# A change to a kernel

A Trainium2 kernel in raw Bass. Each change is traced through the code before it is run; then its result is given, and at the end why.

## The inputs

From the reference program:

~~~python
D_MODEL = 1024
BATCH = 1
SEQ = 1024
DEPTH = 2
N_A = DEPTH // 2
N_B = DEPTH - N_A
RET_HEADS = 4
RET_QK_DIM = D_MODEL // RET_HEADS
RET_V_DIM = 2 * D_MODEL // RET_HEADS
RET_CHUNK = 128
ROPE_BASE = 10000.0
RET_IN_WIDTH = 2 * RET_HEADS * RET_QK_DIM + 2 * RET_HEADS * RET_V_DIM
FOX_HEADS = 16
FOX_HEAD_DIM = D_MODEL // FOX_HEADS
Q_BLOCK = 128
FORGET_BIAS_CENTER = 2.0
D_FF = 4 * D_MODEL
EPS = 1e-6
MAX_POS_OFFSET = 4096
kernel_name = "yoco_retention_forgetting_attention_adaln"
_drawn_inputs = setup_inputs
def setup_inputs(seed: int = 0) -> dict:
    key = jax.random.key(seed)
    ks = jax.random.split(key, 24)
    f32 = jnp.float32
    D = D_MODEL
    def w(k, shape, fan_in, s=1.0):
        return jax.random.normal(k, shape, f32) * (s * fan_in ** -0.5)
    def gain(k, shape):
        return 1.0 + 0.02 * jax.random.normal(k, shape, f32)
    x = jax.random.normal(ks[0], (BATCH, SEQ, D), f32)
    c = jax.random.normal(ks[1], (BATCH, D), f32)
    offset = jax.random.randint(ks[2], (BATCH, 1), 0, MAX_POS_OFFSET, dtype=jnp.int32)
    positions = offset + jnp.arange(SEQ, dtype=jnp.int32)[None, :]
    return {
        "x": x,
        "c": c,
        "positions": positions,
        "norm_mix_gain": gain(ks[3], (DEPTH, D)),
        "norm_mlp_gain": gain(ks[4], (DEPTH, D)),
        "w_ada": w(ks[5], (DEPTH, D, 6 * D), D, 0.5),
        "b_ada": 0.02 * jax.random.normal(ks[6], (DEPTH, 6 * D), f32),
        "w_mlp_in": w(ks[7], (DEPTH, D, D_FF), D),
        "w_mlp_out": w(ks[8], (DEPTH, D_FF, D), D_FF),
        "ret_w_in": w(ks[9], (N_A, D, RET_IN_WIDTH), D),
        "ret_norm_gain": gain(ks[10], (N_A, RET_HEADS, RET_V_DIM)),
        "ret_w_out": w(ks[11], (N_A, RET_HEADS * RET_V_DIM, D), RET_HEADS * RET_V_DIM),
        "kv_norm_gain": gain(ks[12], (D,)),
        "kv_w_ada": w(ks[13], (D, 2 * D), D, 0.5),
        "kv_b_ada": 0.02 * jax.random.normal(ks[14], (2 * D,), f32),
        "kv_w": w(ks[15], (D, 2 * D + FOX_HEADS), D),
        "forget_bias": FORGET_BIAS_CENTER + 0.1 * jax.random.normal(ks[16], (FOX_HEADS,), f32),
        "k_norm_gain": gain(ks[17], (FOX_HEAD_DIM,)),
        "fox_w_in": w(ks[18], (N_B, D, 2 * D), D),
        "q_norm_gain": gain(ks[19], (N_B, FOX_HEAD_DIM)),
        "fox_w_out": w(ks[20], (N_B, D, D), D),
    }
def setup_inputs(seed=0):
    import zlib
    import numpy as np
    out = dict(_drawn_inputs(seed))
    spreads = {}
    factors = {'norm_mix_gain': 7.494,
     'norm_mlp_gain': 4.746,
     'ret_norm_gain': 8.0,
     'kv_norm_gain': 31.413,
     'kv_b_ada': 8.0,
     'forget_bias': 8.0,
     'k_norm_gain': 32.922,
     'q_norm_gain': 32.906}
    for name, (base, spread) in spreads.items():
        noise = np.random.default_rng([zlib.crc32(name.encode()), seed]).standard_normal(out[name].shape)
        drawn = base * np.exp(spread * noise) if base else spread * noise
        out[name] = __import__('jax').numpy.asarray(drawn.astype(out[name].dtype))
    for name, factor in factors.items():
        out[name] = (out[name] * factor).astype(out[name].dtype)
    return out
~~~

## The kernel

This version passes the check below. Parts that the changes do not touch are left out, as marked.

~~~python
from contextlib import ExitStack
import numpy as np
import concourse.bass as bass
from concourse import mybir
ALU = mybir.AluOpType
ACT = mybir.ActivationFunctionType
AX = mybir.AxisListType
F32 = mybir.dt.float32
F32R = mybir.dt.float32r
BF16 = mybir.dt.bfloat16
I32 = mybir.dt.int32
P = 128
D = 1024
S = 1024
KT = D // P
HALF = 512
# ... lines 17 to 41 left out
class Tally:
    def __init__(self, sem):
        self.sem, self.n, self.run = sem, 0, 0
    def add(self, ins):
# ... lines 46 to 56 left out
        self.run = 0
def build(nc, x, vec_a, vec_b, forget_bias, positions, w_ada, kv_w_ada, w_mlp_in, w_mlp_out, ret_w_in,
          ret_w_out, kv_w, fox_w_in, fox_w_out, ret_decay, out):
    with ExitStack() as ctx:
        def sem(name):
            return ctx.enter_context(nc.semaphore(name))
        def sb(name, shape, dt=F32):
            return ctx.enter_context(nc.sbuf_tensor(name, shape, dt))
        def region(nbytes, *layouts):
            base, sets = nc.sbuf_base, []
            for layout in layouts:
                with ExitStack() as scope:
                    sets.append([scope.enter_context(nc.sbuf_tensor(n, s, d)) for n, s, d in layout])
                    assert nc.sbuf_base - base <= nbytes + 64, (layout[0][0], nc.sbuf_base - base)
# ... lines 71 to 84 stand in the diff
            32 * 1024,
            [("z_hi", [P, 4, S], F32R), ("z_lo", [P, 4, S], F32R)],
            [("stage", [P, 6, S], F32), ("cosT", [P, S], F32), ("sinT", [P, S], F32)],
            [("under_stage", [P, 6, S], F32), ("wf_hi", [P, KT, P], F32R), ("wf_lo", [P, KT, P], F32R)],
            [("above_first", [P, 6, S], F32), ("q2_first", [P, S], F32R), ("k2_first", [P, S], F32R)])
        w_raw = sb("w_raw", [P, 2, 2048])
        w_hi = sb("w_hi", [P, 2, 2048], F32R)
        w_lo = sb("w_lo", [P, 2, 2048], F32R)
        (misc,), (q1_first, k1_first) = region(
            20 * 1024, [("misc", [P, 5, S], F32)], [("q1_first", [P, S], F32R), ("k1_first", [P, S], F32R)])
        low_tiles = sb("low_tiles", [P, 2, S])
        ident = sb("ident", [P, P])
        mean_all = sb("mean_all", [P, P])
        mean_head = sb("mean_head", [P, P])
# ... lines 99 to 104 stand in the diff
        c_act = sb("c_act", [P, KT])
        mod = sb("mod", [P, 5, KT])
        gain_now = sb("gain_now", [P, VT])
        neg_max = sb("neg_max", [P, 8])
        max_split = sb("max_split", [P, 16])
        x_sums = sb("x_sums", [P, 8])
        f_bias = sb("f_bias", [FOX_HEADS, 1])
        rstd = low_tiles[:, 0, :]
        rows_a, rows_b = low_tiles[0:112, 1, 0:P], low_tiles[0:67, 1, P:2 * P]
        wf_raw = low_tiles[:, 1, 2 * P:3 * P].rearrange("p (k n) -> p k n", n=FOX_HEADS)
        relu_out = misc[:, 2:4, :]
        sq_out = misc[:, 0:2, :]
        ada_raw = misc[:, 0:2, :]
        ada_acc = misc[:, 2, :]
# ... lines 119 to 122 left out
        y_acc = misc[:, 4, HALF:S]
        probs = misc[:, 0:4, :].rearrange("p a (b n) -> p (a b) n", n=HALF)
# ... lines 125 to 153 left out
        qk_s = scratch("qk_s", (16, P, S))
        g_s = scratch("g_s", (16, P, S))
        v_s = scratch("v_s", (S, 2 * D))
        fk_hi_s, fk_lo_s = scratch("fk_hi_s", (8, P, S)), scratch("fk_lo_s", (8, P, S))
        fq_hi_s, fq_lo_s = scratch("fq_hi_s", (8, P, S)), scratch("fq_lo_s", (8, P, S))
        og_s = scratch("og_s", (8, P, S))
        fv_s = scratch("fv_s", (S, D))
        gate_k_s, gate_q_s = scratch("gate_k_s", (FOX_HEADS, 6, S)), scratch("gate_q_s", (FOX_HEADS, 4, S))
# ... lines 162 to 187 left out
        ysq_added, yvar_full, yvar_ready, yrstd_done = (
            sem("ysq_added"), sem("yvar_full"), sem("yvar_ready"), sem("yrstd_done"))
        wf_hi_done, wf_lo_done, wf_zero = sem("wf_hi_done"), sem("wf_lo_done"), sem("wf_zero")
        f_exp, f_abs, f_ln, f_cum, f_saved = sem("f_exp"), sem("f_abs"), sem("f_ln"), sem("f_cum"), sem("f_saved")
        f_hi_done, f_lo_done = sem("f_hi_done"), sem("f_lo_done")
        qk_hi_done, qk_lo_done = sem("qk_hi_done"), sem("qk_lo_done")
        qk_hi_saved = [sem(f"qk_hi_saved{i}") for i in range(2)]
        fox_qk_loaded = [sem(f"fox_qk_loaded{i}") for i in range(3)]
        fox_v_loaded = [sem(f"fox_v_loaded{i}") for i in range(2)]
        first_qk_loaded, first_v_loaded, first_ones_set, second_qk_loaded = (
            sem("first_qk_loaded"), sem("first_v_loaded"), sem("first_ones_set"), sem("second_qk_loaded"))
        og_loaded = sem("og_loaded")
        s_full, s_read, max_split_done, max_loaded = (
# ... lines 201 to 207 stand in the diff
        NB = len(blocks)
        fox_blocks = [(hf, b, max(P * b, HALF * hf), HALF * (hf + 1) - max(P * b, HALF * hf))
# ... lines 210 to 215 stand in the diff
            return tuple(t[:, h % 3, :] for t in (q1, k1, q2, k2))
        def head_parts(h):
            def head(src):
                return src[h // 2, h % 2 * 64:h % 2 * 64 + 64, :]
            a1, b1, a2, b2 = (t.bitcast(F32) for t in fox_tiles(h))
            return ((a1[0:64], head(fq_lo_s)), (a1[64:128], head(fq_hi_s)), (b1[0:64], head(fk_hi_s)),
                    (b1[64:128], head(fk_lo_s)), (a2[64:68], gate_q_s[h]), (b2[64:70], gate_k_s[h]),
                    (a2[0:64], head(fq_hi_s)), (b2[0:64], head(fk_hi_s)))
        def score_pair(h, t):
            return pair[(h * 9 + t) % 2 + (2 if h == 0 else 0)]
        def probs_slot(e):
            return 4 + e % 4 if e < NF else e % 8
        def probs_before(e):
            return e - 4 if e < NF + 4 else e - 8
# ... lines 230 to 247 left out
        def _(sp):
# ... lines 249 to 251 left out
            def load_pair(p, slot, src, first=False):
                if not first:
                    sp.wait_ge(lo_done, p - 1)
                dst = w_raw[:, slot, :].rearrange("p (k m) -> p k m", k=src.shape[1])
                sp.dma_start(dst, src).then_inc(w_loaded[slot], 16)
# ... lines 257 to 288 left out
            for i, (w_a, col_a) in enumerate([(w_ada[1], 3072), (w_ada[1], 4096), (w_ada[1], 5120), (kv_w_ada, 0)]):
# ... lines 290 to 295 left out
            def mlp_loads(base, layer):
                with sp.Fori(0, 8) as s:
                    for j in range(2):
                        load_pair(s * 4 + (base + j), j, in_pair(w_mlp_in[layer], s * 512 + 256 * j))
                    for j in range(2):
                        load_pair(s * 4 + (base + 2 + j), j, out_pair(w_mlp_out[layer], s * 512, j))
# ... lines 302 to 312 left out
            def save_max(h):
                sp.wait_ge(s_read, h * 9 + 9)
# ... lines 315 to 317 left out
            for g in range(2):
                for j in range(2):
                    load_pair(g * 2 + (W_FOX + j), j, out_pair(fox_w_out, g * 512, j))
                for h in range(9) if g == 0 else range(9, FOX_HEADS):
                    save_max(h)
                    if h == 0:
                        sp.wait_ge(a_full, A_MLP1)
                        for dst, src in head_parts(1)[:4]:
                            sp.dma_start(dst, src).then_inc(second_qk_loaded, 16)
            mlp_loads(W_MLP1, 1)
            for t in range(8):
# ... lines 329 to 332 left out
                sp.dma_start(out[t * P:(t + 1) * P, :], out_stage[:, t, :]).then_inc(out_done, 16)
            sp.wait_ge(out_done, 16 * 8)
        @block.gpsimd
        def _(pool):
            nc.gpsimd.memset(ident[:], 0.0).then_inc(const_step, 1)
            nc.gpsimd.memset(ident_b[:], 0.0).then_inc(const_step, 1)
            nc.gpsimd.memset(mask_b[:], 0.0).then_inc(const_step, 1)
            pool.wait_ge(const_step, 3)
            for m in (ident, ident_b):
                nc.gpsimd.affine_select(out=m[:], in_=m[:], compare_op=ALU.not_equal, fill=1.0, base=0,
                                        pattern=[[-1, P]], channel_multiplier=1).then_inc(const_ready, 1)
            nc.gpsimd.affine_select(out=mask_b[:], in_=mask_b[:], compare_op=ALU.is_ge, fill=MASK, base=0,
                                    pattern=[[-1, P]], channel_multiplier=1).then_inc(const_ready, 1)
            pool.dma_start(misc[:, 3, :].bitcast(I32), positions.partition_broadcast(P))\
# ... lines 347 to 352 stand in the diff
            def spill(slot, dst, waited, value):
                wait_run(waited, value)
                pool.dma_start(dst, stage[:, slot, :]).then_inc(stage_dma[slot], 16)
            def spill_v(dst, unit, a_base, order):
                for n in range(4):
                    slot = T_SLOT + n % 2
                    wait_run(a_free, unit * 8 + (a_base + 2 * n + 2))
                    rows = dst[order[2 * n] * P:(order[2 * n] + 2) * P, bass.ds(unit * HALF, HALF)]
                    pool.dma_start(rows.rearrange("(b p) n -> p b n", p=P),
                                   stage[:, slot, :].rearrange("p (b n) -> p b n", n=HALF))\
                        .then_inc(stage_dma[slot], 16)
            def sum_squares(a):
                for hf in range(2):
                    squares_before, sums_before = 16 * a - 8 + 8 * hf, 10 * (a - 1) + 5 * hf
                    for k in range(1, 6):
# ... lines 368 to 371 left out
                        nc.gpsimd.tensor_tensor(rstd[:, half(hf)], before, squared[:, k % 2, half(hf)], ALU.add)\
# ... lines 373 to 388 left out
            def load_head(h):
                def tokens(src, first, hf):
                    return src[bass.ds(first, 2), :, hf * HALF:(hf + 1) * HALF].rearrange("a p n -> p a n")
                for hf in range(2):
                    cols = slice(hf * HALF, (hf + 1) * HALF)
                    pool.dma_start(rq[:, :, cols], tokens(qk_s, h * 2, hf)).then_inc(ret_loaded[hf], 16)
                    pool.dma_start(rk[:, :, cols], tokens(qk_s, h * 2 + 8, hf)).then_inc(ret_loaded[hf], 16)
                    pool.dma_start(rdec[:, cols], ret_decay[bass.ds(h, 1), :, cols].rearrange("a p n -> p (a n)"))\
                        .then_inc(ret_loaded[hf], 16)
                    rows = v_s[cols, bass.ds(h * RET_DV, RET_DV)].rearrange("(b p) n -> p b n", p=P)
                    pool.dma_start(rv[:, 4 * hf:4 * hf + 4, :], rows).then_inc(ret_loaded[hf], 16)
            def load_gate(h):
                pool.dma_start(rg[:], g_s[bass.ds(h * VT, VT)].rearrange("a p n -> p a n"))\
# ... lines 402 to 425 left out
            for dst, at, row in ((gate_k_s, 0, f_hi_row), (gate_k_s, 1, f_lo_row), (gate_k_s, 2, plus_row),
# ... lines 427 to 429 left out
                pool.dma_start(dst[:, at, :], row).then_inc(f_saved, 16)
            spill_heads(fq_hi_s, fq_lo_s, 8)
            def load_qk(h, done, first=0):
                for dst, src in head_parts(h)[first:]:
                    pool.dma_start(dst, src).then_inc(done, 16)
            def load_v(h):
                at = h % 2 * 64
                rows = fv_s.rearrange("(b p) n -> p b n", p=P)[:, :, h * 64:h * 64 + 64]
                dst, done = (fv_first, first_v_loaded) if h == 0 else (fv[:, h % 2], fox_v_loaded[h % 2])
                pool.dma_start(dst[:, :, at:at + 64], rows).then_inc(done, 16)
            def load_og(pr):
                pool.dma_start(fog[:], og_s[pr]).then_inc(og_loaded, 16)
# ... lines 442 to 464 left out
            for h in range(FOX_HEADS):
                if h and h + 3 < FOX_HEADS:
                    wait_run(st_full, h * NF + NF)
                    load_qk(h + 3, fox_qk_loaded[h % 3])
                if h and h + 2 < FOX_HEADS:
                    wait_run(pv_done, h * NF + NF)
# ... lines 471 to 476 left out
        def _(act):
# ... lines 478 to 490 left out
            def root(n, src, dst, scale):
                act.wait_ge(stat_full, n)
                nc.scalar.activation(dst, src, ACT.Ln, scale=scale, bias=EPS).then_inc(var_ready, 1)
                act.wait_ge(var_ready, n)
                nc.scalar.activation(dst, dst, ACT.Exp, scale=-0.5).then_inc(rstd_done, 1)
            def half_root(a, hf):
                root(2 * a + hf, stat_ps(a, hf), rstd[:, half(hf)], 1.0)
            def h_high(b, pos):
                hf, k = h_item(b, pos)
                act.wait_ge(xn_ready, 16 * b + pos + 1)
                nc.scalar.activation(h_hi[:, k, half(hf)], h_temp(b, pos), ACT.Identity,
# ... lines 502 to 524 left out
            for t in range(8):
# ... lines 526 to 528 left out
                nc.scalar.activation(squared[:, t % 2, :], xin[t], ACT.Square, accum_out=x_sums[:, t:t + 1])\
# ... lines 530 to 537 left out
            nc.scalar.activation(cosT[:], cosT[:], ACT.Sin, scale=-1.0, bias=float(np.pi / 2)).then_inc(trig_done, 1)
# ... lines 539 to 547 left out
            def v_trip(i, w_base, a_base, t_base, stage_free, order, after=None):
# ... lines 549 to 551 left out
                for n, t in enumerate(order):
# ... lines 553 to 563 left out
            def ret_head(h):
                def y_out(hf):
# ... lines 566 to 581 left out
                    nc.scalar.activation(rstd_ret, bank[7], ACT.Ln, scale=float(D // RET_DV), bias=EPS)\
                      .then_inc(yvar_ready, 1)
                    act.wait_ge(yvar_ready, h * 2 + (hf + 1))
                    nc.scalar.activation(rstd_ret, rstd_ret, ACT.Exp, scale=-0.5).then_inc(yrstd_done, 1)
# ... lines 586 to 617 left out
            def head_norm_phase(trips, w_base, a_base, slot_base, u_base):
# ... lines 619 to 625 left out
                def head_root(i, j):
# ... lines 627 to 630 left out
                    nc.scalar.activation(t, t, ACT.Exp, scale=-0.5).then_inc(hrstd_done, 1)
# ... lines 632 to 673 left out
            nc.scalar.activation(misc[0:FOX_HEADS, 1, :], misc[0:FOX_HEADS, 1, :], ACT.Exp, scale=-1.0)\
# ... lines 675 to 685 left out
            def exps(h, n):
                e, w = h * NF + n, fox_blocks[n][3]
                act.wait_ge(st_full, e + 1)
                if probs_before(e) >= 0:
                    act.wait_ge(pv_done, probs_before(e) + 1)
                nc.scalar.activation(probs[:, probs_slot(e), 0:w], bank[4 + e % 2][:, 0:w], ACT.Exp).then_inc(exp_done, 1)
            def inverse_sum(h, n):
                sums = slice(64 - 64 * (h % 2), 128 - 64 * (h % 2))
                v = h * 2 + n
                act.wait_ge(pv_done, h * NF + (HF0, NF)[n])
# ... lines 696 to 699 left out
                nc.scalar.activation(log_sum[sums, n, :], log_sum[sums, n, :], ACT.Exp, scale=-1.0).then_inc(inv_done, 1)
            def z_high(pr, n):
                cols = slice(HALF * n, HALF * (n + 1))
                act.wait_ge(y_gated, pr * 4 + n + 3)
                nc.scalar.activation(z_hi[:, pr % 4, cols], y_fox[:, cols], ACT.Copy).then_inc(z_hi_done, 1)
            for h in range(FOX_HEADS):
                for n in range(NF):
# ... lines 707 to 723 left out
            for t in (0, 1, 2, 3, 4, 6):
                act.wait_ge(a_full, A_OUT + t + 1)
                nc.scalar.activation(out_stage[:, t, :], pair[(A_OUT + t) % 2], ACT.Copy).then_inc(a_free, 1)
        @block.vector
        def _(dve):
            step = Tally(dve_step)
            TT, TS, STT = nc.vector.tensor_tensor, nc.vector.tensor_scalar, nc.vector.scalar_tensor_tensor
            def chain(ins):
                step.add(ins)
                dve.wait_ge(dve_step, step.now())
            def prep(p, slot):
                dve.wait_ge(hi_done, p + 1)
                TT(w_lo[:, slot, :], w_raw[:, slot, :], w_hi[:, slot, :].bitcast(F32), ALU.subtract)\
                    .then_inc(lo_done, 1)
            def ada_tile(chunk, k):
# ... lines 739 to 746 left out
                else:
                    dve.wait_ge(ada_acc_done, chunk * 8 + k)
                    ins = STT(out=ada_acc, in0=raw, scalar=c_act[:, k:k + 1], in1=ada_acc,
                              op0=ALU.mult, op1=ALU.add)
                ins.then_inc(ada_acc_done, 1)
            def ada_columns(chunk, src=ada_ps):
                dve.wait_ge(ada_ps_done, chunk + 1)
                cols = bass.ds(chunk * 8, 8)
                TT(ada[:, cols], src[:, 0:8], bias_a[:, cols], ALU.add).then_inc(ada_read, 1)
            def modulation(b, scale_at, gain_at):
                STT(out=mod[:, b, :], in0=ada[:, scale_at:scale_at + KT], scalar=1.0,
                    in1=vec[:, gain_at:gain_at + KT], op0=ALU.add, op1=ALU.mult).then_inc(mod_done, 1)
# ... lines 759 to 763 left out
            def h_low(b, pos):
                hf, k = h_item(b, pos)
                dve.wait_ge(h_hi_done, 16 * b + pos + 1)
                STT(out=h_lo[:, k, half(hf)], in0=h_temp(b, pos), scalar=ada[:, H_SHIFT[b] + k:H_SHIFT[b] + k + 1],
                    in1=h_hi[:, k, half(hf)].bitcast(F32), op0=ALU.add, op1=ALU.subtract).then_inc(h_lo_done, 1)
# ... lines 769 to 775 left out
            nc.vector.memset(neg_max[:], 0.0).then_inc(hn_done, 2)
# ... lines 777 to 785 left out
            c1 = 6.28125
            c2 = float(np.float32(round((TWO_PI - c1) * 2 ** 20) / 2 ** 20))
            c3 = float(np.float32(TWO_PI - c1 - c2))
# ... lines 789 to 791 left out
            angle = w_raw[:, 1, 0:S]
            chain(nc.vector.tensor_copy(posf, misc[:, 3, :].bitcast(I32)))
            chain(TS(angle, posf, vec[:, FREQ:FREQ + 1], None, ALU.mult))
            chain(TS(turns, angle, 1 / TWO_PI, MAGIC, ALU.mult, ALU.add))
            chain(TS(posf, turns, MAGIC, None, ALU.subtract))
            for c in (c1, c2, c3):
                chain(STT(out=angle, in0=posf, scalar=-c, in1=angle, op0=ALU.mult, op1=ALU.add))
# ... lines 799 to 820 left out
            def rotary(unit, j):
# ... lines 822 to 824 left out
                step.add(TT(t1, x1, sinT[:], ALU.mult))
                chain(TT(t2, x2, sinT[:], ALU.mult))
                step.add(TT(x1, x1, cosT[:], ALU.mult))
                chain(TT(x2, x2, cosT[:], ALU.mult))
                step.add(TT(x1, x1, t2, ALU.subtract))
                TT(x2, x2, t1, ALU.add).then_inc(rot_done, 1)
# ... lines 831 to 853 left out
            def add_job(d_job, q, gate, ring):
                dve.wait_ge(d_full, d_job + (q + 1))
                x_half = xT[:, q % 8, half(q // 8)]
                STT(out=x_half, in0=bank[ring[q % 4]], scalar=ada[:, gate + q % 8:gate + q % 8 + 1],
                    in1=x_half, op0=ALU.mult, op1=ALU.add).then_inc(d_free, 1)
            def next_input(a, b, first, d_end, gate, ring, next_pair, scale_at, gain_at):
                def add(q):
                    add_job(d_end - 16, q, gate, ring)
                for q in range(first, 8):
                    add(q)
# ... lines 864 to 868 left out
                add(8)
                add(9)
                scaled(b, 2)
                h_low(b, 1)
                add(10)
                add(11)
# ... lines 875 to 877 left out
                for n in range(4):
                    add(12 + n)
# ... lines 880 to 885 left out
            def ret_head(h, add):
                chain(nc.vector.tensor_copy(gain_now[:], vec[:, bass.ds(h * VT + RET_G, VT)]))
                def scores(n):
                    hf, b, q0, w = blocks[n]
                    dve.wait_ge(score_full, h * NB + (n + 1))
                    TT(rs[:, n % 2, 0:w], bank[4 + n % 2][:, 0:w], rdec[:, q0 - P * b:q0 - P * b + w], ALU.mult)\
                        .then_inc(score_done, 1)
                def z(hf, v):
                    cols = slice(hf * HALF, (hf + 1) * HALF)
# ... lines 895 to 899 left out
                    STT(out=z_ret[:, v % 2, :], in0=y_ret[:, v, :], scalar=gain_now[:, v:v + 1],
                        in1=rg[:, v, cols], op0=ALU.mult, op1=ALU.mult).then_inc(y_used, 1)
                    dve.wait_ge(y_used, h * 8 + (4 * hf + v + 1))
                    dve.wait_ge(yrstd_done, h * 2 + (hf + 1))
                    TT(z_ret[:, v % 2, :], z_ret[:, v % 2, :], rstd_ret, ALU.mult).then_inc(z_ready, 1)
                def z_low(hf, v):
                    cols = slice(hf * HALF, (hf + 1) * HALF)
                    n = h * 8 + (4 * hf + v + 1)
                    dve.wait_ge(z_hi_done, n)
                    TT(z_lo[:, v, cols], z_ret[:, v % 2, :], z_hi[:, v, cols].bitcast(F32), ALU.subtract)\
                        .then_inc(z_lo_done, 1)
                def add_squares(hf, v):
# ... lines 912 to 915 left out
                    TT(y_acc, before, y_sq[:, v % 2, :], ALU.add).then_inc(ysq_added, 1)
# ... lines 917 to 930 left out
                add(0)
                add(1)
                for v in range(VT):
                    z(1, v)
                    if v:
                        z_low(1, v - 1)
                        add(v + 1)
                z_low(1, 3)
            with dve.Fori(0, RET_HEADS - 1) as h:
                step.loop(h, 1)
                def add(q):
                    add_job(h * 16, q, ADA0 + 16, RING_RET)
                ret_head(h, add)
                for q in range(5, 16):
                    if q == 12:
                        prep(h * 2 + (W_RET + 2), 0)
                    add(q)
# ... lines 948 to 950 left out
            def mlp(w_base, a_base, d_base, z_base, ready_base, gate):
                def slice_(s, fin=False):
                    def low(j):
                        dve.wait_ge(z_hi_done, s * 4 + (z_base + j + 1))
                        dve.wait_ge(z_ready, s * 4 + (ready_base + j + 1))
                        TT(z_lo[:, j, :], sq_out[:, j % 2, :], z_hi[:, j, :].bitcast(F32), ALU.subtract)\
                            .then_inc(z_lo_done, 1)
                    for j in range(4):
# ... lines 959 to 962 left out
                        TT(sq_out[:, j % 2, :], relu_out[:, j % 2, :], relu_out[:, j % 2, :], ALU.mult)\
# ... lines 964 to 977 left out
            def head_norms(trips, w_base, a_base, u_base, gain_at):
# ... lines 979 to 982 left out
                def low(u, j):
                    dve.wait_ge(qk_hi_done, u + (j + 1))
                    TT(stage[:, j, :], stage[:, j, :], qk_hi[:, j % 2, :].bitcast(F32), ALU.subtract)\
# ... lines 986 to 999 left out
            TT(wf_lo[:, :, 0:H16], wf_raw, wf_hi[:, :, 0:H16].bitcast(F32), ALU.subtract).then_inc(wf_lo_done, 1)
# ... lines 1001 to 1008 left out
            dve.wait_ge(a_free, A_FF + 1)
            STT(out=f_soft, in0=f_val, scalar=-1.0, in1=f_val, op0=ALU.mult, op1=ALU.max).then_inc(f_abs, 1)
            nc.vector.memset(f_one, 1.0)
            dve.wait_ge(f_ln, 1)
            chain(STT(out=f_soft, in0=f_val, scalar=0.0, in1=f_soft, op0=ALU.min, op1=ALU.subtract))
            nc.vector.tensor_tensor_scan(f_val, f_one, f_soft, 0.0, ALU.mult, ALU.add).then_inc(f_cum, 1)
            nc.vector.memset(minus_row, -1.0).then_inc(f_lo_done, 1)
            dve.wait_ge(f_hi_done, 1)
            TT(f_lo_row, f_val, f_hi_row, ALU.subtract).then_inc(f_lo_done, 1)
            chain(TS(vec[:, QG:QG + 1], vec[:, QG:QG + 1], float(FOX_DH) ** -0.5, None, ALU.mult))
            for j in range(2):
                dve.wait_ge(stage_dma[T_SLOT + j], T_FQ)
            head_norms(2, W_FQ, A_FQ, 8, QG)
# ... lines 1022 to 1029 stand in the diff
                dve.wait_ge(max_split_done, h * 2 + 1)
                TT(max_split[:, 8:16], neg_max[:], max_split[:, 0:8], ALU.subtract).then_inc(max_split_done, 1)
            def copy_max(h):
                dve.wait_ge(s_full, h * 9 + 9)
                nc.vector.tensor_copy(max_rows, score_pair(h, 8)[0:16, 0:P]).then_inc(s_read, 1)
            def y_gate(h, n):
                cols = slice(HALF * n, HALF * (n + 1))
                mine, sums = (slice(64 * p, 64 * p + 64) for p in (h % 2, 1 - h % 2))
                v = h * 2 + n
                dve.wait_ge(inv_done, v + 1)
                if h % 2 == 0 and h:
                    dve.wait_ge(z_lo_done, Z_FOX + h - 1 + n)
                TT(y_fox[mine, cols], bank[6 + n][mine, :], log_sum[sums, n, :], ALU.mult).then_inc(y_read, 1)
                if h % 2 == 0 and n == 0:
                    dve.wait_ge(og_loaded, h * 8 + 16)
                dve.wait_ge(y_read, v + 1)
                TT(y_fox[mine, cols], y_fox[mine, cols], fog[mine, cols], ALU.mult).then_inc(y_gated, 1)
            def z_low(pr, n):
                cols = slice(HALF * n, HALF * (n + 1))
                dve.wait_ge(z_hi_done, Z_FOX + pr * 2 + n + 1)
                TT(z_lo[:, pr % 4, cols], y_fox[:, cols], z_hi[:, pr % 4, cols].bitcast(F32), ALU.subtract)\
                    .then_inc(z_lo_done, 1)
            prep(W_OG + 1, 1)
            nc.vector.memset(fv_first[:, :, 64:128], 1.0).then_inc(first_ones_set, 1)
            prep(W_OG + 2, 0)
            for t in range(4):
                row_max(0, t)
            prep(W_OG + 3, 1)
            for t in range(4, 8):
                row_max(0, t)
            split_max(0)
            prep(W_OG + 4, 0)
            copy_max(0)
# ... lines 1063 to 1090 stand in the diff
                    z_low(h // 2, 0)
                    z_low(h // 2, 1)
                    prep(g * 2 + (W_FOX + 1), 1)
                    if g == 0:
                        for q in range(16):
                            if q == 12:
                                prep(W_FOX + 2, 0)
                            add_job(D_FOX, q, ADA1 + 16, RING_FOX)
            next_input(3, 4, 0, D_MLP1, ADA1 + 16, RING_FOX, W_MLP1, ADA1 + 32, MLP_G + 8)
            mlp(W_MLP1, A_MLP1, D_MLP1, Z_MLP1, ZR_MLP1, ADA1 + 40)
            for q in range(16):
                add_job(D_END - 16, q, ADA1 + 40, RING_MLP)
            for t in (5, 7):
                dve.wait_ge(a_full, A_OUT + t + 1)
                nc.vector.tensor_copy(out_stage[:, t, :], pair[(A_OUT + t) % 2]).then_inc(out_copied, 1)
        @block.tensor
        def _(pe):
            MM = nc.tensor.matmul
            def split_product(outs, hi, lo, b_hi, b_lo, k, last_k, begin, end):
                first, last = k == 0, k == last_k
                for hf in range(2):
                    cols = slice(hf * HALF, (hf + 1) * HALF)
                    m = MM(outs[hf], hi, b_hi[:, k, cols], start=first, stop=False)
                    if begin is not None and hf == 0:
                        m.then_inc(begin, 1)
                    MM(outs[hf], hi, b_lo[:, k, cols], start=False, stop=False)
                for hf in range(2):
                    cols = slice(hf * HALF, (hf + 1) * HALF)
                    m = MM(outs[hf], lo, b_hi[:, k, cols], start=False, stop=last)
                if last:
                    m.then_inc(end, 1)
            def in_unit(p, slot, u, a_job, a_par):
# ... lines 1123 to 1126 left out
                for k in range(KT):
                    split_product(outs, in_part(w_hi, slot, u, k), in_part(w_lo, slot, u, k), h_hi, h_lo, k,
                                  KT - 1, w_begun if (u == 0 and k == 0) else None, a_full)
            def out_halves(p, d_job, ring, k_major, z_ready, after=None, begun=False):
                pe.wait_ge(lo_done, p + 1)
                for hf in range(2):
                    for g in range(2):
# ... lines 1134 to 1138 left out
                        for m, k in steps:
# ... lines 1140 to 1146 left out
                            mm = MM(out_bank, hi, z_hi[:, k, half(hf)], start=k == 0, stop=False)
                            if (hf, m, k) == (1, 4, 0) or (hf, m, k) == (0, 0, 0) and not begun:
                                mm.then_inc(w_begun, 1)
                            MM(out_bank, hi, z_lo[:, k, half(hf)], start=False, stop=False)
                            mm = MM(out_bank, lo, z_hi[:, k, half(hf)], start=False, stop=k == 3)
# ... lines 1152 to 1157 left out
            def norm_sums(a, hf):
                squares_before = 16 * a - 8 + 8 * hf
                for n, src in enumerate((rstd, squared[:, 0, :], squared[:, 1, :])):
# ... lines 1161 to 1164 left out
                    m = MM(stat_ps(a, hf), mean_all[:], src[:, half(hf)], start=n == 0, stop=n == 2)
# ... lines 1166 to 1170 left out
            def ada_sums(chunk, first=False, ada_ps=ada_ps):
# ... lines 1172 to 1174 left out
                for c in range(8):
                    m = MM(ada_ps[:, c:c + 1], ada_acc[:, c * P:(c + 1) * P], one_col[:, 0:1], start=c == 0, stop=c == 7,
# ... lines 1177 to 1194 left out
            for t in range(8):
                m = MM(first_stat_ps[:, t * P:(t + 1) * P], x_sums[:, t:t + 1].broadcast_to([P, P]), ident[:],
# ... lines 1197 to 1199 left out
            def v_unit(i, w_base, a_base, order, between=None, upper_free=None):
                for slot in range(2):
                    pe.wait_ge(lo_done, i * 2 + (w_base + slot + 1))
                    for n, t in enumerate(order):
# ... lines 1204 to 1208 left out
                        for k in range(4):
                            kt, cols = slot * 4 + k, slice(k * HALF, (k + 1) * HALF)
                            m = MM(bank[t], h_hi[:, kt, tokens], w_hi[:, slot, cols], start=kt == 0, stop=False)
                            if n == 0 and k == 0:
                                m.then_inc(w_begun, 1)
                            MM(bank[t], h_hi[:, kt, tokens], w_lo[:, slot, cols], start=False, stop=False)
                            m = MM(bank[t], h_lo[:, kt, tokens], w_hi[:, slot, cols], start=False, stop=kt == KT - 1)
# ... lines 1216 to 1220 left out
            def in_two_units(p, slot, a_job, a_par, b, between=None):
                pe.wait_ge(lo_done, p + 1)
                outs = [(bank[2 * par], bank[2 * par + 1]) for par in (a_par, (a_par + 1) % 2)]
                for hf in range(2):
                    both = [(k, (0, 1)) for k in range(KT - 3 * hf)]
                    steps = both + [(k, (u,)) for u in range(2) for k in range(len(both), KT)]
                    for k, units in steps:
# ... lines 1228 to 1230 left out
                        for u in units:
                            if hf == 0 and k == 0:
                                pe.wait_ge(a_free, a_job - 1 + u)
                            m = MM(outs[u][hf], w[u][0], h_hi[:, k, half(hf)], start=k == 0, stop=False)
                            if hf == 0 and k == 0 and u == 0:
                                m.then_inc(w_begun, 1)
                            MM(outs[u][hf], w[u][1], h_hi[:, k, half(hf)], start=False, stop=False)
                        pe.wait_ge(h_lo_done, n)
                        for u in units:
                            m = MM(outs[u][hf], w[u][0], h_lo[:, k, half(hf)], start=False, stop=k == KT - 1)
# ... lines 1241 to 1274 left out
            def ret_head(h, after=None):
                pe.wait_ge(ret_loaded[0], h * 64 + 64)
                pe.wait_ge(d_free, h * 16 + 1)
                def score(n):
# ... lines 1279 to 1283 left out
                    for d in range(2):
                        m = MM(bank[4 + n % 2][:, 0:w], rk[:, d, b * P:(b + 1) * P], rq[:, d, q0:q0 + w],
# ... lines 1286 to 1289 left out
                def value(n):
# ... lines 1291 to 1295 left out
                    for v in range(VT):
                        m = MM(bank[v][:, HALF - w:HALF], rv[:, b, v * P:(v + 1) * P], rs[:, n % 2, 0:w],
# ... lines 1298 to 1300 left out
                def y_sums(hf):
                    pe.wait_ge(ysq_added, h * 6 + (3 * hf + 3))
                    MM(bank[7], mean_all[:], y_acc, start=True, stop=True).then_inc(yvar_full, 1)
# ... lines 1304 to 1335 left out
            def head_sums(u, j):
# ... lines 1337 to 1339 left out
                for hf in range(2):
                    cols = slice(hf * HALF, (hf + 1) * HALF)
                    m = MM(pair[2 + j % 2][:, cols], mean_head[:], stage[:, T_SLOT + j % 2, cols], start=True, stop=True)
# ... lines 1343 to 1347 left out
            for k in range(KT):
                split_product((bank[2 * (A_FF % 2)], bank[2 * (A_FF % 2) + 1]), wf_hi[:, k, :], wf_lo[:, k, :],
                              h_hi, h_lo, k, KT - 1, None, a_full)
# ... lines 1351 to 1354 left out
            def score_tile(h, t):
                job, i = h * 9 + t, 7 - t
                a1, b1, a2, b2 = fox_tiles(h)
                if t == 0 and h == 0:
                    pe.wait_ge(hvar_ready, 16)
                    pe.wait_ge(first_qk_loaded, 128)
                elif t == 0:
                    pe.wait_ge(fox_qk_loaded[h % 3], 128 * (h // 3 + (h % 3 > 0)) - (64 if h % 3 == 1 else 0))
                if t == 0 and h == 1:
                    pe.wait_ge(second_qk_loaded, 64)
                    pe.wait_ge(a_free, A_MLP1)
                if t == 0 and h == 9:
                    pe.wait_ge(d_free, D_FOX + 17)
                if job >= 2:
                    pe.wait_ge(s_read, job - 1)
                dst, mine, w = score_pair(h, t), slice(i * P, (i + 1) * P), P * (i + 1)
                chunks = [(c, min(w, c + HALF)) for c in range(0, w, HALF)]
# ... lines 1372 to 1379 stand in the diff
                nc.tensor.transpose(score_pair(h, 8)[0:16, 0:P], max_split[:], ident[:]).then_inc(s_full, 1)
            def logits(h, n):
                hf, b, q0, w = fox_blocks[n]
                e = h * NF + n
                a1, b1, a2, b2 = fox_tiles(h)
                if n == 0:
                    pe.wait_ge(max_loaded, 32 * (h + 1))
# ... lines 1387 to 1402 stand in the diff
                elif n == 0:
                    pe.wait_ge(fox_v_loaded[h % 2], 16 * (h // 2 + h % 2))
                if n == 0 and h == 1:
                    pe.wait_ge(ones_set, 2)
                if b == 0 and v >= 2:
                    pe.wait_ge(y_read, v - 1)
                keys = fv_first[:, b, :] if h == 0 else fv[:, h % 2, b, :]
                MM(bank[6 + hf][:, HALF - w:HALF], keys, probs[:, probs_slot(e), 0:w],
                   start=b == 0, stop=n in (HF0 - 1, NF - 1)).then_inc(pv_done, 1)
            for i in range(2):
                for j in range(4):
                    in_unit(i * 2 + (W_OG + j // 2), j // 2, j % 2, i * 4 + (A_OG + j), (A_OG + j) % 2)
                    for t in {(0, 2): (0, 1), (0, 3): (2, 3), (1, 0): (4, 5), (1, 1): (6, 7)}.get((i, j), ()):
                        score_tile(0, t)
                    if (i, j) == (1, 2):
# ... lines 1418 to 1426 stand in the diff
                        if n == transpose_at(h):
                            max_transpose(h + 1)
                    values(h, n)
                if h % 8 == 7:
                    g = h // 8
                    pe.wait_ge(s_read, min(h + 2, FOX_HEADS) * 9)
                    def z_ready(hf, k):
                        pe.wait_ge(z_lo_done, g * 8 + (Z_FOX + 2 * k + hf + 1))
                    out_halves(g * 2 + W_FOX, g * 16 + D_FOX, RING_FOX, 0, z_ready, sums_after(3) if g else None)
            def out_transpose(t):
                if t == 7:
                    pe.wait_ge(out_copied, 1)
                else:
                    pe.wait_ge(a_free, A_OUT + t - 1)
# ... lines 1441 to 1454 left out
def kernel(x, c, positions, norm_mix_gain, norm_mlp_gain, w_ada, b_ada, w_mlp_in, w_mlp_out, ret_w_in,
# ... lines 1456 to 1462 left out
    ahead = np.arange(S)[None, :] - np.arange(P)[:, None]
# ... lines 1464 to 1483 left out
    res = nc.dram_tensor("out", (S, D), F32, kind="ExternalOutput").ap()
    build(nc, *args, res)
    r = run_bass_kernel_spmd(nc, [arrays], core_ids=[0])
    return np.asarray(r.results[0]["out"]).reshape(1, S, D)
~~~

## The check

Each version is built for the chip and then run in the instruction-level simulator with its race detector on. The run must end, and the outputs must be finite and agree with the reference within bounds. A version can fail by a data race, a semaphore race, a deadlock, NaN or inf, wrong values, a read of memory that it has not written, or a refusal by the build. The simulator fills memory that was never written with NaN and refuses most reads of bytes that still belong to an earlier tile. The race detector takes semaphore waits and drains, with what follows from them, as order. Queue order serves between TensorE's matmuls and transposes, except in the row-tile case below; on another engine it does not order a compute instruction's write after an earlier compute instruction's read, whatever the distance. It also counts as data races, when nothing orders them, two engines on one PSUM bank and 32-partition quadrant, reads included; two matmuls from different row tiles of one tiling mode into one bank and quadrant; and two Pool instructions in which different Q7 cores both read or both write the same 16 partitions, the cores being counted from each operand's start partition. A wait on an engine's compute instruction covers its earlier compute instructions. Most reads of SBUF or PSUM bytes last written under another tensor's name are refused, padding included.

## Change 1, to the kernel above

~~~diff
--- before.py
+++ after.py
@@ -71,14 +71,14 @@
             sb(f"region_of_{layouts[0][0][0]}", [P, nbytes // 4])
             return sets
         xT = sb("xT", [P, KT, S])
-        ((h_hi, h_lo), (rq, rk, rv, rg, rdec, rs), (q1, k1, q2, k2, fv, fog), (out_stage,),
+        ((h_hi, h_lo), (rq, rk, rv, rg, rdec, rs), (q1, k1, q2, k2, fv, fog, row_mask), (out_stage,),
          (ada_first,)) = region(
             64 * 1024,
             [("h_hi", [P, KT, S], F32R), ("h_lo", [P, KT, S], F32R)],
             [("rq", [P, 2, S], F32), ("rk", [P, 2, S], F32), ("rv", [P, 8, RET_DV], F32),
              ("rg", [P, VT, S], F32), ("rdec", [P, S], F32), ("rs", [P, 2, HALF], F32)],
             [("q1", [P, 3, S], F32R), ("k1", [P, 3, S], F32R), ("q2", [P, 3, S], F32R), ("k2", [P, 3, S], F32R),
-             ("fv", [P, 2, 8, P], F32), ("fog", [P, S], F32)],
+             ("fv", [P, 2, 8, P], F32), ("fog", [P, S], F32), ("row_mask", [P, S], BF16)],
             [("out_stage", [P, 8, S], F32)],
             [("ada_first", [P, 2 * KT, S], F32)])
         (z_hi, z_lo), (stage, cosT, sinT), (_, wf_hi, wf_lo), (_, q2_first, k2_first) = region(
@@ -99,6 +99,7 @@
         one_col = sb("one_col", [P, 1])
         ident_b = sb("ident_b", [P, P], BF16)
         mask_b = sb("mask_b", [P, P], BF16)
+        keep_b = sb("keep_b", [P, P], BF16)
         ada = sb("ada", [P, 112])
         bias_a = sb("bias_a", [P, 112])
         vec = sb("vec", [P, 67])
@@ -201,7 +202,8 @@
             sem("s_full"), sem("s_read"), sem("max_split_done"), sem("max_loaded"))
         st_full, exp_done, pv_done = sem("st_full"), sem("exp_done"), sem("pv_done")
         log_done, inv_done, y_read, y_gated = sem("log_done"), sem("inv_done"), sem("y_read"), sem("y_gated")
-        ones_set = sem("ones_set")
+        ones_set, mask_set, mask_done = sem("ones_set"), sem("mask_set"), sem("mask_done")
+        keep_step, keep_ready = sem("keep_step"), sem("keep_ready")
         out_copied, out_done = sem("out_copied"), sem("out_done")
         blocks = [(hf, b, max(P * b, HALF * hf), HALF * (hf + 1) - max(P * b, HALF * hf))
                   for hf in range(2) for b in range(4 * hf + 4)]
@@ -210,6 +212,7 @@
                       for hf, order in ((0, (0, 1, 2, 3)), (1, (0, 1, 7, 2, 6, 3, 5, 4))) for b in order]
         NF = len(fox_blocks)
         HF0 = 4
+        edges = [n for n, (hf, b, _, _) in enumerate(fox_blocks) if b >= 4 * hf]
         def fox_tiles(h):
             if h == 0:
                 return q1_first[:], k1_first[:], q2_first[:], k2_first[:]
@@ -347,6 +350,10 @@
                 .then_inc(pos_loaded, 16)
             for t in range(8):
                 pool.dma_start(xin[t], x[t * P:(t + 1) * P, :]).then_inc(stage_dma[t], 16)
+            nc.gpsimd.memset(keep_b[:], 3e38).then_inc(keep_step, 1)
+            pool.wait_ge(keep_step, 1)
+            nc.gpsimd.affine_select(out=keep_b[:], in_=keep_b[:], compare_op=ALU.is_ge, fill=0.0, base=0,
+                                    pattern=[[1, P]], channel_multiplier=-1).then_inc(keep_ready, 1)
             def wait_run(waited, value):
                 pool.wait_ge(const_ready, 3)
                 pool.wait_ge(waited, value)
@@ -1022,8 +1029,19 @@
             def row_max(h, t):
                 dve.wait_ge(s_full, h * 9 + t + 1)
                 i = 7 - t
-                nc.vector.tensor_reduce(neg_max[:, i:i + 1], score_pair(h, t)[:, 0:P * (i + 1)],
-                                        AX.X, ALU.max, negate=True).then_inc(s_read, 1)
+                tile, w = score_pair(h, t), P * (i + 1)
+                if h == 0:
+                    nc.vector.tensor_reduce(neg_max[:, i:i + 1], tile[:, 0:w], AX.X, ALU.max, negate=True)\
+                        .then_inc(s_read, 1)
+                else:
+                    nc.vector.tensor_tensor_reduce(out=tile[:, 0:w], in0=tile[:, 0:w], in1=row_mask[:, S - w:S],
+                                                   scale=-1.0, scalar=3e38, op0=ALU.add, op1=ALU.min,
+                                                   accum_out=neg_max[:, i:i + 1]).then_inc(s_read, 1)
+            def cut_edge(h, n):
+                e = h * NF + n
+                dve.wait_ge(exp_done, e + 1)
+                tile = probs[:, probs_slot(e), 0:P]
+                TT(tile, tile, keep_b[:], ALU.min).then_inc(mask_done, 1)
             def split_max(h):
                 dve.wait_ge(s_read, h * 9 + 8)
                 nc.vector.tensor_copy(max_split[:, 0:8].bitcast(F32R), neg_max[:]).then_inc(max_split_done, 1)
@@ -1063,28 +1081,43 @@
             dve.wait_ge(a_full, A_MLP1)
             nc.vector.memset(fv[:, 1, :, 0:64], 1.0).then_inc(ones_set, 1)
             nc.vector.memset(fv[:, 0, :, 64:128], 1.0).then_inc(ones_set, 1)
+            nc.vector.memset(row_mask[:, 0:S - P], 0.0).then_inc(mask_set, 1)
+            nc.vector.tensor_copy(row_mask[:, S - P:S], mask_b[:]).then_inc(mask_set, 1)
+            dve.wait_ge(keep_ready, 1)
+            dve.wait_ge(mask_set, 2)
             def next_max(h, tiles):
                 if h + 1 < FOX_HEADS:
                     for t in tiles:
                         row_max(h + 1, t)
             for h in range(FOX_HEADS):
+                for n in range(4):
+                    cut_edge(h, n)
+                    if h % 8:
+                        next_max(h, (n,))
+                    if h % 8 and n == 1:
+                        y_gate(h - 1, 1)
                 if h % 8 == 0:
                     next_max(h, (0, 1))
                     y_gate(h, 0)
-                    next_max(h, (2, 3, 4, 5, 6, 7))
+                    cut_edge(h, 6)
+                    next_max(h, (2, 3, 4, 5))
+                    cut_edge(h, 8)
+                    next_max(h, (6, 7))
                 else:
-                    next_max(h, (0, 1))
-                    y_gate(h - 1, 1)
-                    next_max(h, (2, 3, 4))
+                    next_max(h, (4,))
                     if h % 2 == 0:
                         z_low(h // 2 - 1, 0)
                         z_low(h // 2 - 1, 1)
                     next_max(h, (5,))
                     y_gate(h, 0)
+                    cut_edge(h, 6)
                     next_max(h, (6, 7))
+                    cut_edge(h, 8)
                 if h + 1 < FOX_HEADS:
                     split_max(h + 1)
                     copy_max(h + 1)
+                cut_edge(h, 10)
+                cut_edge(h, 11)
                 if h % 8 == 7:
                     g = h // 8
                     y_gate(h, 1)
@@ -1372,8 +1405,10 @@
                 for c0, c1 in chunks:
                     MM(dst[:, c0:c1], a1[:, mine], b1[:, c0:c1], start=True, stop=False)
                 for c0, c1 in chunks:
-                    MM(dst[:, c0:c1], a2[0:68, mine], b2[0:68, c0:c1], start=False, stop=c1 < w)
-                MM(dst[:, w - P:w], ident_b[:], mask_b[:], start=False, stop=True).then_inc(s_full, 1)
+                    m = MM(dst[:, c0:c1], a2[0:68, mine], b2[0:68, c0:c1], start=False, stop=h > 0 or c1 < w)
+                if h == 0:
+                    m = MM(dst[:, w - P:w], ident_b[:], mask_b[:], start=False, stop=True)
+                m.then_inc(s_full, 1)
             def max_transpose(h):
                 pe.wait_ge(max_split_done, h * 2 + 2)
                 pe.wait_ge(s_read, h * 9 + 7)
@@ -1387,16 +1422,15 @@
                 if e >= 2:
                     pe.wait_ge(exp_done, e - 1)
                 dst, keys, cols = bank[4 + e % 2][:, 0:w], slice(b * P, (b + 1) * P), slice(q0, q0 + w)
-                on_edge = b >= 4 * hf
                 MM(dst, b1[:, keys], a1[:, cols], start=True, stop=False)
-                m = MM(dst, b2[0:70, keys], a2[0:70, cols], start=False, stop=not on_edge)
-                if on_edge:
-                    m = MM(dst[:, 0:P], mask_b[:], ident_b[:], start=False, stop=True)
-                m.then_inc(st_full, 1)
+                MM(dst, b2[0:70, keys], a2[0:70, cols], start=False, stop=True).then_inc(st_full, 1)
             def values(h, n):
                 hf, b, q0, w = fox_blocks[n]
                 e, v = h * NF + n, h * 2 + hf
-                pe.wait_ge(exp_done, e + 1)
+                if n in edges:
+                    pe.wait_ge(mask_done, h * len(edges) + edges.index(n) + 1)
+                else:
+                    pe.wait_ge(exp_done, e + 1)
                 if n == 0 and h == 0:
                     pe.wait_ge(first_v_loaded, 16)
                     pe.wait_ge(first_ones_set, 1)
@@ -1418,9 +1452,10 @@
                         max_transpose(0)
             for h in range(FOX_HEADS):
                 logits(h, 0)
+                logits(h, 1)
                 for n in range(NF):
-                    if n + 1 < NF:
-                        logits(h, n + 1)
+                    if n + 2 < NF:
+                        logits(h, n + 2)
                     if h + 1 < FOX_HEADS:
                         for t in tiles_at(h, n):
                             score_tile(h + 1, t)
~~~

### Trace

1. Hunks in order.
- Region: `row_mask` [P, S] BF16 joins the third layout of the 64 KiB region.
- New `keep_b` [P, P] BF16; semaphores `mask_set`, `mask_done`, `keep_step`, `keep_ready`; list `edges`.
- Pool: memset of `keep_b` to 3e38, then `affine_select` with fill 0.
- `row_max`: for h > 0 a `tensor_tensor_reduce` in place on the PSUM score tile with `row_mask`; new `cut_edge`, a `min` on `probs`.
- DVE: fills `row_mask`; eight `cut_edge` calls per head are woven into the loop.
- `score_tile`: the mask matmul stays for h == 0 only.
- `logits`: the mask matmul is removed; `values` waits on `mask_done` for edge blocks.
- PE loop: `logits` runs two blocks ahead instead of one.

2. Space. Per partition q1, k1, q2, k2 take 4 × 12288 = 49152 bytes, `fv` 8192, `fog` 4096, together 61440. `row_mask` adds 2048: 63488, under the assert's 65536 + 64. `keep_b` adds 256 bytes outside the region; the total cannot be formed from the printed lines.

3. Does `row_mask` clobber a live tile? It sits at bytes 61440 to 63487, inside `h_lo` (32768 to 65535). Its writes follow `dve.wait_ge(a_full, A_MLP1)`, the wait before the `fv` memsets. The last printed readers of `h_lo` before the head loop are the eight `in_unit` jobs, and the PE wait `pe.wait_ge(a_free, A_MLP1)` at head 1 fits that count. Both column ranges, 0:896 and 896:1024, are written under the name `row_mask`, and `dve.wait_ge(mask_set, 2)` precedes the first read in `row_max(1, 0)`. The slice `S - w:S` is 0:1024 for t = 0 and 896:1024 for t = 7, so the masked block always meets tile columns `w - P:w`.

4. `row_max` for h > 0. One input is PSUM and one SBUF, and the output is a 4-byte write to the score banks, which the PSUM rules allow. The form min of −(score + mask), seeded 3e38, equals the negated masked maximum. PE rewrites that pair only after `pe.wait_ge(s_read, job - 1)`, which is the increment of job − 2, now the writer. Whether the builder accepts a 1024-column PSUM output in this instruction is not settled by the printed lines.

5. `keep_b`. With `pattern=[[1, P]]` and `channel_multiplier=-1` the tested value is j − p, kept at 3e38 where j ≥ p and 0 elsewhere. In `logits` partitions are keys and columns queries. An edge block has q0 = P·b, so column j is query P·b + j and partition p is key P·b + p; keeping j ≥ p is causal. `keep_step` orders memset and select, and `dve.wait_ge(keep_ready, 1)` precedes the first `cut_edge`.

6. `mask_done` counts. `fox_blocks` gives n = 0..3 for hf 0, then b = 0, 1, 7, 2, 6, 3, 5, 4 for n = 4..11. Edges need b ≥ 4·hf: n = 0, 1, 2, 3, 6, 8, 10, 11. DVE cuts in that same order in both branches. `values(0, 6)` waits for 5, `values(7, 11)` for 64, `values(15, 11)` for 128; each is the matching cut. ACT rewrites a `probs` slot after `pv_done` reaches `probs_before(e) + 1`, and that `values` waited for its cut, so the cut is ordered before the rewrite.

7. Two-ahead `logits`. `logits(h, n + 2)` writes `bank[4 + e % 2]` after `pe.wait_ge(exp_done, e - 1)`, the exp of block e − 2 in the same bank. That exp needs `pv_done` for e − 6 (head 0) or e − 10, long issued. NF = 12 is even, so parity holds across heads. This wait also replaces nothing: `values` keeps a wait covering its own exp on both branches.

8. Can PE and DVE wait on each other? `values(h, n)` now needs DVE to reach `cut_edge(h, n)`. For h % 8 ≠ 0, `cut_edge(h, 1)` stands behind `row_max(h + 1, 0)`, so tile 0 must be issued by n = 1, tile 1 by n = 2, tile 2 by n = 3, tile 5 by n = 6, tile 7 by n = 8 and the transpose by n = 10. `tiles_at`, `transpose_at` and ACT's order inside its loop are left out, so this is not decided here.

9. What does the exp see now? Before, on edge blocks `MM(dst[:, 0:P], mask_b[:], ident_b[:], ...)` added MASK to future keys ahead of `ACT.Exp`. Now the exp reads the raw logit minus the row maximum, and that maximum is still causal (step 4, and the kept matmul for h == 0). Nothing bounds a future key's logit by it. The activation has no scale and no clamp.

10. Size of the excess, dot product. q and k are normalised per head, with gains near 32.9 each and `FOX_DH ** -0.5` = 1/8. A dot of two unit-RMS 64-vectors has spread about 8, so logits have spread about 32.9 × 32.9 × 8 / 8 ≈ 1083. For query 0 of head 0 the causal maximum is its own single score; 127 future keys lie in block n = 0, and the largest of them sits some 2.5 spreads up, about 2700. The fp32 exp overflows above about 88.7. Across the first rows of 16 heads an excess far above 89 is certain.

11. Does the forget term cancel it? The bias is about 2 × 8 = 16; the data part has the size of `kv_norm_gain`, about 31, so many gates have log values of tens below zero. The cumulative sum falls along the sequence, so cum(query) − cum(key) is positive for a future key and adds to the excess, by hundreds or more over 127 positions. It makes the overflow worse.

12. What follows. `exps(0, 0)` writes values beyond fp32 range into `probs[:, 4, 0:128]` below the diagonal, which is +inf in fp32 arithmetic. The Trainium skill, ScalarE: Activation LUTs, gives +Inf for a +Inf input and speaks of clamping out-of-range inputs, without stating the result for a finite input of 2000. `cut_edge` then takes min(inf, 0) = 0 there, and kept entries are at most about 1, so `values` reads finite data and the final output can be right. The inf nevertheless exists in SBUF between ACT's write and DVE's cut, and DVE reads it as an operand.

13. Weighing. No race was found in the printed lines; the riskiest new access, the in-place PSUM write in `row_max`, is closed by `pe.wait_ge(s_read, job - 1)`. A deadlock (step 8) and a build refusal (step 4) are possible but unshown. The overflow in `exps(0, 0)` is certain on every schedule for these inputs and comes at the first block of the first head, ahead of the waits in step 8. A pass remains possible if only final outputs are tested for finiteness, since the `min` removes the inf. Counting inf on the way as a failure, the version is expected to fail with inf out of the unmasked exp.

Verdict before the run: it produces NaN or inf (chance of passing: 27 in 100).

### Result

The version produced NaN or inf.

~~~text
NonfiniteError: dt.float32@ps_set+2048:[[4096, 128], [1, 512]]_acted has 651 nonfinite elements, 0.99334716796875%
~~~

## Trying a fix

Step 12 found this fault. `ps_set+2048` with row step 4096 is `bank[4]`; width 512 there fits, among edge blocks, only n = 0, as in `exps(0, 0)`. The 651 are 0.993 percent of 65536. The logit needs a bound before `ACT.Exp`; doing it on ScalarE leaves other waits alone.

~~~diff
--- before.py
+++ after.py
@@ -204,5 +204,5 @@
         log_done, inv_done, y_read, y_gated = sem("log_done"), sem("inv_done"), sem("y_read"), sem("y_gated")
         ones_set, mask_set, mask_done = sem("ones_set"), sem("mask_set"), sem("mask_done")
-        keep_step, keep_ready = sem("keep_step"), sem("keep_ready")
+        keep_step, keep_ready, cap_done = sem("keep_step"), sem("keep_ready"), sem("cap_done")
         out_copied, out_done = sem("out_copied"), sem("out_done")
         blocks = [(hf, b, max(P * b, HALF * hf), HALF * (hf + 1) - max(P * b, HALF * hf))
@@ -696,5 +696,10 @@
                 if probs_before(e) >= 0:
                     act.wait_ge(pv_done, probs_before(e) + 1)
-                nc.scalar.activation(probs[:, probs_slot(e), 0:w], bank[4 + e % 2][:, 0:w], ACT.Exp).then_inc(exp_done, 1)
+                tile, sign = bank[4 + e % 2][:, 0:w], 1.0
+                if n in edges:
+                    nc.scalar.activation(tile, tile, ACT.Relu, scale=-1.0).then_inc(cap_done, 1)
+                    act.wait_ge(cap_done, h * len(edges) + edges.index(n) + 1)
+                    sign = -1.0
+                nc.scalar.activation(probs[:, probs_slot(e), 0:w], tile, ACT.Exp, scale=sign).then_inc(exp_done, 1)
             def inverse_sum(h, n):
                 sums = slice(64 - 64 * (h % 2), 128 - 64 * (h % 2))
~~~

On edge blocks `ACT.Relu` leaves max(-x, 0), so the exp takes min(x, 0) and stays at or below 1; `cut_edge` still zeroes future keys. Kept logits exceed 0 only by rounding. The `cap_done` wait orders read after write, and PE rewrites the bank after `exp_done`. One semaphore is added. The hidden risk is steps 4 and 8: a deadlock behind the woven `cut_edge` calls or a fault in `row_max`, neither reached before. Chance of passing: 71 in 100.

The patched version passed the check.

The run confirms a bounded exp, and that the woven `cut_edge` calls and the two-ahead `logits` do not deadlock; no run tested those hunks alone, and the patched version was not run on a chip. The patch cures the fault and keeps the whole change, at one more ScalarE instruction and wait per edge block. On "neither reached before": `row_max(0, t)` precedes `exps(0, 0)`; only its h > 0 branch did not. That `ps_set+2048` is `bank[4]` rests on left-out lines, and the message names no head: `exps(0, 0)` is inferred from step 10.

## Why change 1 failed

The rule that decides comes from the message: a nonfinite result of an activation stops the run, before `cut_edge` can zero it. In the kernel before the change, `MM(dst[:, 0:P], mask_b[:], ident_b[:], start=False, stop=True)` stood ahead of `st_full` and protected the same `ACT.Exp` line.

On a chip (not run), `TT(tile, tile, keep_b[:], ALU.min)` would turn +inf or a clamped maximum into 0 before `values` reads it, so likely only the checker objects.

The trace in hindsight. The forecast was right; steps 9 and 10 decided it, and they hold. Step 7's label `(head 0)` is too narrow: `probs_before` subtracts 4 up to NF + 4 = 16, so the exps of the first four blocks of head 1 also need e − 6; its conclusion stands.

The result settles step 13's doubt: finiteness is tested at the activation, not only at outputs. It settles step 4's doubt: the build accepted the PSUM `tensor_tensor_reduce`, which the patched version keeps. The patched version also settles step 8: with every `cut_edge` call left in its place, it ran to the end.

Step 3 rested on the unprinted `A_MLP1`, and step 11 guessed the gate sizes. Step 10's 2700 is the largest future score before the row maximum is subtracted, an estimate only.

To carry over. When a mask moves from before an exp to after it, check whether the subtracted maximum still bounds the masked entries, and size their excess from the input gains against the fp32 exp limit of about 88.7.
